# A change to a kernel

A Trainium2 kernel in raw Bass. Each change is traced through the code before it is run; then its result is given, and at the end why.

## The inputs

From the reference program:

~~~python
D_MODEL = 1024
BATCH = 1
SEQ = 256
DEPTH = 1
POOL_WINDOWS = (2, 4, 8, 16)
POOL_GROUPS = 4
POOL_GROUP_DIM = 128
POOL_WIDTH = POOL_GROUPS * POOL_GROUP_DIM
SB_HEADS = 8
SB_HEAD_DIM = 64
SB_WIDTH = SB_HEADS * SB_HEAD_DIM
Q_BLOCK = 128
IN_COLS = POOL_WIDTH + 3 * SB_WIDTH + 2 * D_MODEL
N_EXPERTS = 32
TOP_K = 4
D_EXPERT = D_MODEL
SWIGLU_LIMIT = 7.0
SWIGLU_ALPHA = 1.702
EXPERT_BLOCK = 256
EPS = 1e-6
kernel_name = "hybrid_pool_stickbreaking_moe_block"
_drawn_inputs = setup_inputs
def setup_inputs(seed: int = 0) -> dict:
    key = jax.random.key(seed)
    ks = jax.random.split(key, 20)
    f32 = jnp.float32
    nrm = lambda k, shape, fan_in: jax.random.normal(k, shape, f32) * (fan_in ** -0.5)
    L = DEPTH
    return {
        "x": jax.random.normal(ks[0], (BATCH, SEQ, D_MODEL), f32),
        "norm1_g": 1.0 + 0.05 * jax.random.normal(ks[1], (L, D_MODEL), f32),
        "w_in": nrm(ks[2], (L, D_MODEL, IN_COLS), D_MODEL),
        "q_norm_g": 1.0 + 0.05 * jax.random.normal(ks[3], (L, SB_HEAD_DIM), f32),
        "k_norm_g": 1.0 + 0.05 * jax.random.normal(ks[4], (L, SB_HEAD_DIM), f32),
        "w_pool_grp": nrm(ks[5], (L, POOL_GROUPS, POOL_GROUP_DIM, POOL_GROUP_DIM), POOL_GROUP_DIM),
        "pool_scale": 1.0 + 0.1 * jax.random.normal(ks[6], (L, POOL_WIDTH), f32),
        "w_pool_up": nrm(ks[7], (L, POOL_WIDTH, D_MODEL), POOL_WIDTH),
        "w_attn_up": nrm(ks[8], (L, SB_WIDTH, D_MODEL), SB_WIDTH),
        "w_out": nrm(ks[9], (L, D_MODEL, D_MODEL), D_MODEL),
        "norm2_g": 1.0 + 0.05 * jax.random.normal(ks[10], (L, D_MODEL), f32),
        "w_router": nrm(ks[11], (L, D_MODEL, N_EXPERTS), D_MODEL),
        "b_router": 0.01 * jax.random.normal(ks[12], (L, N_EXPERTS), f32),
        "w_gate_up": nrm(ks[13], (L, N_EXPERTS, D_MODEL, 2 * D_EXPERT), D_MODEL),
        "b_gate_up": 0.01 * jax.random.normal(ks[14], (L, N_EXPERTS, 2 * D_EXPERT), f32),
        "w_down": nrm(ks[15], (L, N_EXPERTS, D_EXPERT, D_MODEL), D_EXPERT),
        "b_down": 0.01 * jax.random.normal(ks[16], (L, N_EXPERTS, D_MODEL), f32),
    }
def setup_inputs(seed=0):
    import zlib
    import numpy as np
    out = dict(_drawn_inputs(seed))
    spreads = {}
    factors = {'b_router': 3.474, 'b_gate_up': 8.0, 'b_down': 8.0, 'q_norm_g': 3.04}
    for name, (base, spread) in spreads.items():
        noise = np.random.default_rng([zlib.crc32(name.encode()), seed]).standard_normal(out[name].shape)
        drawn = base * np.exp(spread * noise) if base else spread * noise
        out[name] = __import__('jax').numpy.asarray(drawn.astype(out[name].dtype))
    for name, factor in factors.items():
        out[name] = (out[name] * factor).astype(out[name].dtype)
    return out
~~~

## The kernel

This version passes the check below. Parts that the changes do not touch are left out, as marked.

~~~python
from contextlib import ExitStack
import concourse.bass as bass
from concourse import mybir
P = 128
ALU = mybir.AluOpType
ACT = mybir.ActivationFunctionType
F32 = mybir.dt.float32
F32R = mybir.dt.float32r
BF16 = mybir.dt.bfloat16
I32 = mybir.dt.int32
U32 = mybir.dt.uint32
AX_X = mybir.AxisListType.X
WINDOWS = (2, 4, 8, 16)
TOP_K = 4
LIMIT = 7.0
ALPHA = 1.702
EPS = 1e-6
FAR = 1000.0
TAKEN = 3.0e38
MASKED = -1.0e30
def hybrid_block_kernel(nc, x, norm1_g, w_in, q_norm_g, k_norm_g, w_pool_grp, pool_scale, w_pool_up,
                        w_attn_up, w_out, norm2_g, w_router, b_router, w_gate_up, b_gate_up, w_down,
                        b_down, out):
    D = x.shape[2]
    S = x.shape[1]
    T = S // P
    KD = D // P
    E = w_router.shape[2]
    HD = q_norm_g.shape[1]
    HEADS = w_attn_up.shape[1] // HD
    PAIRS = HEADS // 2
    G = len(WINDOWS)
    BLK = 512
    FH = D // 2
    SLOTS = 64
    MAX_OVER = S * TOP_K // SLOTS
    ITEMS = E + MAX_OVER
    COLS = ITEMS + 2
    NSLOT = 2 * KD
    NDOWN = KD // 2
    NGATE = KD // 2
    PAD = max(WINDOWS)
    EARLY = 5
# ... lines 44 to 47 left out
    with ExitStack() as ctx:
        def sb(name, shape, dt=F32):
            return ctx.enter_context(nc.sbuf_tensor(name, shape, dt))
        def sem(name):
            return ctx.enter_context(nc.semaphore(name))
# ... lines 53 to 63 left out
        iota64 = sb("iota64", [P, SLOTS])
        ones_bf = sb("ones_bf", [P, P], BF16)
        below_bf = sb("below_bf", [P, P], BF16)
        cols = sb("cols", [P, 24])
        router_w = sb("router_w", [P, KD, E])
# ... lines 69 to 89 left out
        NRAW, NHI, BW = 5, 2, KD * BLK
        HW = BW // 2
        HI_AT, PR_AT = 6, 5
        def buffer(name, at, dt):
            return nc.alloc_sbuf_tensor_at(name, [P, BW], dt, offset=ring_at + at * BW * 4)
# ... lines 95 to 120 left out
        UW = PAD + S
# ... lines 122 to 172 left out
        bank = [ctx.enter_context(nc.psum_tensor(f"bank{i}", [P, 512], F32)) for i in range(8)]
        acc, (glu_b, lin_b, y_b, t_b) = bank[0:4], bank[4:8]
        s_x = [sem(f"x_loaded{t}") for t in range(T)]
        s_small, s_rw = sem("small_loaded"), sem("gains_loaded")
        s_g1, s_cols2 = sem("first_gains_loaded"), sem("all_cols_ready")
        s_bias = sem("biases_loaded")
        BLOCKS = ["q", "k", "v", "u", "gp0", "gp1", "pool_up", "ga0", "ga1", "attn_up", "out0", "out1"]
# ... lines 180 to 185 left out
        s_dve, s_dve2 = sem("dve_order"), sem("dve_loop_order")
# ... lines 187 to 230 left out
        NROWS = ROW_K + 1
        UNITS = [("u", 0), ("u", 1), ("gp0", 0), ("gp0", 1), ("mix", 0), ("mix", 1), ("gp1", 0), ("gp1", 1)] \
            + [("pool_up", j) for j in range(4)] + [("ga0", 0), ("ga0", 1), ("ga1", 0), ("ga1", 1)] \
            + [("attn_up", j) for j in range(4)]
        STEP = {0: 0, 1: 1, 2: 2, 3: 3, 6: 4, 7: 5}
# ... lines 236 to 248 left out
        BOTH, ONE, TWO = slice(0, 2), slice(0, 1), slice(1, 2)
        HI_OF = {0: (4, BOTH), 3: (5, ONE), 5: (5, TWO), 6: (6, BOTH), 8: (7, BOTH), 10: (8, ONE), 12: (8, TWO),
                 13: (9, ONE), 14: (9, TWO), 15: (10, ONE), 16: (10, TWO), 18: (11, ONE)}
        LO_OF = {0: (4, BOTH), 3: (5, ONE), 5: (5, TWO), 6: (6, BOTH), 9: (7, ONE), 10: (7, TWO), 11: (8, ONE),
                 13: (8, TWO), 14: (9, ONE), 15: (9, TWO), 17: (10, ONE)}
        FIRST_CHUNKS = [slice(0, 1), slice(1, 2)] + [slice(k, k + 2) for k in range(2, KD, 2)]
        def pieces(b):
            if b == 0:
                return [(ks.start * BLK, (ks.stop - ks.start) * BLK, i + 1) for i, ks in enumerate(FIRST_CHUNKS)]
            before = 1 + KD // 2 + 2 * (b - 1)
            return [(i * HW, HW, before + i + 1) for i in range(2)]
        def unit_wait(eng, n):
            eng.wait_ge(s_ev, n + 1)
        PROJ = (6, 2, 4)
        TR = (0, 6)
        def xT_of(k):
            return bank[5][:, 0:S] if k == 0 else bank[k // 2][:, (k % 2) * S:(k % 2 + 1) * S]
        def head_bank(h):
            return 2 * (h // 2 % 3) + h % 2
        SLOT = ((4, 5, 6, 7, 8, 9, 10, 11), (0, 1, 12, 13, 2, 3, 14, 15))
        IN_ROWS = [s // 2 for s in (8, 10) + SLOT[1][::2]]
        LOADS = [[1 + (c in IN_ROWS) for c in range(NSLOT // 2)],
                 [1 + (c in IN_ROWS or c in (SLOT[0][0] // 2, SLOT[0][2] // 2)) for c in range(NSLOT // 2)]]
        @block.sync
        def _(sp):
# ... lines 274 to 295 left out
            sp.dma_start(router_w[:], w_router[0].rearrange("(k p) e -> p k e", p=P)).then_inc(s_small, 16)
            sp.dma_start(router_b[:], b_router[0:1, :].to_broadcast([P, E])).then_inc(s_small, 16)
            with nc.allow_non_contiguous_dma(reason="one gain per partition and chunk, 4 KB in all"):
                sp.dma_start(pair_gain[:].rearrange("p (c j) -> p c j", j=2),
# ... lines 300 to 306 left out
            def gate_to(half, c):
                s = SLOT[half][2 * c]
                return gate_ring[:, s:s + 2, :].rearrange("p j n -> p (j n)"), s_gl[s // 2]
            def load_gate(e, half, c):
                dst, done = gate_to(half, c)
                sp.dma_start(dst, w_gate_up[0, e, 2 * c * P:2 * (c + 1) * P, :].rearrange("(p j) n -> p (j n)", j=2)) \
                  .then_inc(done, 16)
            def load_gate_at(e, half, c):
                dst, done = gate_to(half, c)
                sp.dma_start(dst, w_gate_up[0, bass.ds(e, 1), 2 * c * P:2 * (c + 1) * P, :]
                             .rearrange("a (p j) n -> p (a j n)", j=2)).then_inc(done, 16)
            def down_to(c):
                return down_ring[:, c].rearrange("p j n -> p (j n)")
            def load_down(e, c):
                sp.dma_start(down_to(c), w_down[0, e, 2 * c * P:2 * (c + 1) * P, :]
                             .rearrange("(p j) n -> p (j n)", j=2)).then_inc(s_dl[c], 16)
            def down_src(e, c):
                return w_down[0, bass.ds(e, 1), 2 * c * P:2 * (c + 1) * P, :] \
                    .rearrange("a (p j) n -> p (a j n)", j=2)
# ... lines 326 to 329 left out
            def load_gate_rows(e, s, j):
                half = 0 if s in SLOT[0] else 1
                c = SLOT[half].index(s) // 2
                sp.dma_start(gate_ring[:, s, :],
                             w_gate_up[0, e, 2 * c * P:2 * (c + 1) * P, :].rearrange("(p j) n -> p j n", j=2)[:, j]) \
                  .then_inc(s_gl[s // 2], 16)
# ... lines 336 to 388 left out
            def item(n):
                return sp.value_load(item_table[0:1, bass.ds(n, 1)], min_val=0, max_val=E - 1)
            def gate_of(e, previous, half):
                for c in range(NGATE):
                    sp.wait_ge(s_gu, previous * (2 * KD) + (half * KD + 2 * c + 2))
                    load_gate_at(e, half, c)
            def down_of(e, previous, half):
                for c in range(NDOWN):
                    sp.wait_ge(s_du, previous * (2 * NDOWN) + ((half + 1) * NDOWN + c + 1))
                    sp.dma_start(down_to(c), down_src(e, c)).then_inc(s_dl[c], 16)
# ... lines 399 to 414 left out
        def _(pool):
            order = [0]
            def link(ins):
                order[0] += 1
                ins.then_inc(s_pool, 1)
                pool.wait_ge(s_pool, order[0])
            consts = [0]
            def const(ins):
                consts[0] += 1
                ins.then_inc(s_const, 1)
                pool.wait_ge(s_const, consts[0])
            def select(view, compare, fill, mult=1, step=-1, base=0, n=P):
                return nc.gpsimd.affine_select(out=view, in_=view, compare_op=compare, fill=fill, base=base,
                                               pattern=[[step, n]], channel_multiplier=mult)
            def power(dst, src, n):
                return nc.gpsimd.tensor_tensor(dst, src, tiny[:, 6:7].to_broadcast([P, n]), ALU.pow)
            link(nc.gpsimd.memset(ident[:], 0.0))
            const(select(ident[:], ALU.not_equal, 1.0))
# ... lines 433 to 439 left out
            const(nc.gpsimd.memset(minus, -1.0))
            const(nc.gpsimd.memset(ones_bf[:], 1.0))
            link(nc.gpsimd.memset(below_bf[:], 1.0))
            const(select(below_bf[:], ALU.is_gt, 0.0, mult=-1, step=1))
            const(nc.gpsimd.iota(iota64[:], pattern=[[1, SLOTS]], base=int(FAR), channel_multiplier=0,
                                 allow_small_or_imprecise_dtypes=True))
            link(nc.gpsimd.memset(item_sel[:], 0.0))
            for part in range(3):
# ... lines 448 to 463 left out
            const(nc.gpsimd.iota(o_j, pattern=[[1, MAX_OVER]], base=0, channel_multiplier=0,
                                 allow_small_or_imprecise_dtypes=True))
            const(nc.gpsimd.iota(o_e, pattern=[[0, 1]], base=0, channel_multiplier=1,
                                 allow_small_or_imprecise_dtypes=True))
            const(nc.gpsimd.memset(o_neg, -float(SLOTS)))
            pool.wait_ge(s_mean, 5)
            power(tiny[:, 5:6], tiny[:, 3:4], 1).then_inc(s_rstd, 1)
            pool.wait_ge(s_rstd, 5)
        N_CONST = 15
        @block.scalar
        def _(act):
# ... lines 475 to 478 left out
            for r, src in ((ROW_Q, q_norm_g), (ROW_K, k_norm_g)):
                act.dma_start(rows[r:r + 1, :].rearrange("o (h d) -> o h d", d=HD),
                              src.unsqueeze(1).to_broadcast([1, 2, HD])).then_inc(s_rw, 16)
            act.wait_ge(s_const, 1)
            nc.scalar.activation(tiny[:, 10:11], ident[:, 0:1], ACT.Copy)
            def split(b, which=slice(0, None)):
                for lo, n, number in pieces(b)[which]:
                    h = lo // HW
                    if b >= NHI:
                        act.wait_ge(*used(b - NHI, h))
                    if b == 0:
                        act.wait_ge(s_block0[number - 1], 16)
                    else:
                        act.wait_ge(s_load[b % NRAW][h], 16 * ((b if b % NRAW else b - NRAW) // NRAW) + 16)
                    nc.scalar.activation(w_hi[b % NHI][:, lo:lo + n], raw[b % NRAW][:, lo:lo + n], ACT.Copy) \
                        .then_inc(s_hi, 1)
# ... lines 495 to 592 left out
            def rounded(t):
                for n in range(2):
                    nc.scalar.activation(parts[:, t, n * FH:(n + 1) * FH], x1[:, t, n * FH:(n + 1) * FH], ACT.Copy,
                                         scale=tiny[:, 4 + t:5 + t]).then_inc(s_p1, 1)
            def rounded_rest(t, n):
                act.wait_ge(s_rest, 2 * t + n + 1)
                nc.scalar.activation(parts[:, t, D + n * FH:D + (n + 1) * FH], rest[t][:, n * FH:(n + 1) * FH],
                                     ACT.Copy).then_inc(s_p1, 1)
            def x1_back(t):
                for n in range(2):
                    nc.scalar.activation(acc[2 * t + n][:], x1[:, t, n * FH:(n + 1) * FH], ACT.Copy).then_inc(s_back, 1)
# ... lines 604 to 638 left out
            act.wait_ge(s_tab, 1)
            nc.scalar.activation(o_T, t_b[0:E, :].rearrange("p (a n) -> p a n", n=P), ACT.Copy).then_inc(s_oTT, 1)
            act.wait_ge(s_glu, 1)
            nc.scalar.activation(sig, glu, ACT.Sigmoid, scale=ALPHA).then_inc(s_sig, 1)
# ... lines 643 to 674 left out
        def _(dve):
            order = [0]
            def link(ins):
                order[0] += 1
                ins.then_inc(s_dve, 1)
                dve.wait_ge(s_dve, order[0])
            def tt(o, a, b, op):
                return nc.vector.tensor_tensor(o, a, b, op)
            def mean(n, view, width):
                nc.vector.tensor_scalar(view[0], view[1], 1.0 / width, EPS, ALU.mult, ALU.add).then_inc(s_mean, 1)
# ... lines 685 to 694 left out
            def split(b, which=slice(0, None)):
                for lo, n, number in pieces(b)[which]:
                    dve.wait_ge(s_hi, number)
                    tt(w_lo[b % NRAW][:, lo:lo + n], raw[b % NRAW][:, lo:lo + n], w_hi_f[b % NHI][:, lo:lo + n],
                       ALU.subtract).then_inc(s_lo, 1)
# ... lines 700 to 721 left out
            for n, dst in enumerate((qn, kn)):
# ... lines 723 to 737 left out
                for t in range(T):
                    tt(dst[:, t].rearrange("p (h d) -> p h d", d=HD),
                       bank[PROJ[n] + t][:].rearrange("p (h d) -> p h d", d=HD),
                       v[:, t * HEADS:(t + 1) * HEADS].unsqueeze(2).to_broadcast([P, HEADS, HD]), ALU.mult) \
                        .then_inc(s_qkn, 1)
                if n == 0:
# ... lines 744 to 757 left out
            for v in (uT, sumA, sumB):
                link(nc.vector.memset(v[:, :, 0:PAD], 0.0))
            def bias_rest(count, stage, part):
                dve.wait_ge(s_cast, count)
                tt(stage, stage, part, ALU.subtract).then_inc(s_left, 1)
            def window_means():
                for g, w in enumerate(WINDOWS):
                    s = (sumA, sumB)[g % 2][:, g]
                    link(tt(s[:, 0:PAD], s[:, PAD:2 * PAD], inv_count[:, g, :], ALU.mult))
                    nc.vector.scalar_tensor_tensor(out=uT[:, g, 2 * PAD:], in0=s[:, 2 * PAD:], scalar=1.0 / w,
                                                   in1=uT[:, g, 2 * PAD:], op0=ALU.mult, op1=ALU.subtract)
                    link(tt(uT[:, g, PAD:2 * PAD], s[:, 0:PAD], uT[:, g, PAD:2 * PAD], ALU.subtract))
                nc.vector.memset(tiny[:, 7:8], 0.0).then_inc(s_dT, 1)
            def merged_rest(j):
                dve.wait_ge(s_mhi, j + 1)
                dve.wait_ge(s_mf, j + 1)
                tt(act_in[:, 1, 2 * j:2 * j + 2, :], gate_p[:, 2 * j:2 * j + 2, :],
                   carve(act_f[:, 0, :], 2 * j * S, 2, S), ALU.subtract).then_inc(s_mrg, 1)
            for n, (name, j) in enumerate(UNITS):
# ... lines 777 to 797 left out
                both = bank[6 + n % 2][:].rearrange("p (a n) -> p a n", n=S)
                scale = rstd_rows.unsqueeze(1).to_broadcast([P, 2, S])
                if name == "u":
                    dve.wait_ge(s_unit, n + 1)
# ... lines 802 to 856 left out
            def add_x(n, t):
                dve.wait_ge(s_wo, 2 * n + t + 1)
                return tt(x1[:, t, n * FH:(n + 1) * FH], acc[2 * t + n][:], x_sb[:, t, n * FH:(n + 1) * FH], ALU.add)
            def mean_square(t):
                dve.wait_ge(s_sumsq, 7 + t)
                mean(3 + t, (tiny[:, 2 + t:3 + t], tiny[:, t:t + 1]), D)
            def router_in(t):
                dve.wait_ge(s_hnT, t + 1)
                tt(hT[:, 0:KD // 2, t * P:(t + 1) * P], bank[4 + 2 * t][:].rearrange("p (a n) -> p a n", n=P),
                   cols[:, ROW_G2:ROW_G2 + KD // 2].unsqueeze(2).to_broadcast([P, KD // 2, P]), ALU.mult) \
                    .then_inc(s_hT2, 1)
            def remainder(t, n):
                dve.wait_ge(s_p1, 4 * t + n + 1)
                cut = slice(n * FH, (n + 1) * FH)
                nc.vector.scalar_tensor_tensor(out=rest[t][:, cut], in0=x1[:, t, cut], scalar=tiny[:, 4 + t:5 + t],
                                               in1=parts[:, t, cut], op0=ALU.mult, op1=ALU.subtract) \
                    .then_inc(s_rest, 1)
            def third_part(t, n):
                dve.wait_ge(s_p1, 4 * t + n + 3)
                tt(parts[:, t, 2 * D + n * FH:2 * D + (n + 1) * FH], rest[t][:, n * FH:(n + 1) * FH],
                   parts[:, t, D + n * FH:D + (n + 1) * FH], ALU.subtract).then_inc(s_parts, 1)
            def top(t):
                dve.wait_ge(s_lg, t + 1)
                dve.wait_ge(s_rstd, 4 + t)
                link(nc.vector.scalar_tensor_tensor(out=r_lg[:, t, 0:E], in0=bank[4 + 2 * t][:, 0:E],
                                                    scalar=tiny[:, 4 + t:5 + t], in1=router_b[:], op0=ALU.mult,
                                                    op1=ALU.add))
                link(nc.vector.max(r_top[:, t], r_lg[:, t, 0:E]))
                link(nc.vector.memset(r_top[:, t, TOP_K:], -TAKEN))
            def chosen(t):
                link(nc.vector.match_replace(out=r_left[:, t], in_to_replace=r_top[:, t], in_values=r_lg[:, t],
                                             imm_value=TAKEN))
                tt(r_sel[:, t], r_left[:, t, 0:E], r_lg[:, t, 0:E], ALU.not_equal).then_inc(s_sel, 1)
            def selector(half, col, signal):
                nc.vector.tensor_copy(sel_item[:, half, :], item_sel[:, col].to_broadcast([3 * E, SLOTS])) \
                    .then_inc(signal, 1)
            dve.wait_ge(s_const, 11)
# ... lines 894 to 919 left out
            dve.wait_ge(s_cnt, 1)
            link(nc.vector.scalar_tensor_tensor(out=pos_item[:, :, 0:E], in0=t_b[:, 0:T * E].rearrange("p (t e) -> p t e", e=E),
                                                scalar=FAR, in1=r_sel, op0=ALU.add, op1=ALU.mult))
            def places(at):
                tt(place_bf.rearrange("p t (j s) -> p t j s", s=SLOTS),
                   iota64[:].unsqueeze(1).unsqueeze(1).to_broadcast([P, T, 2, SLOTS]),
                   pos_item[:, :, at].unsqueeze(3).to_broadcast([P, T, 2, SLOTS]), ALU.is_equal).then_inc(s_onehot, 1)
            def gated(at):
                tt(place_g.rearrange("p t (j s) -> p t j s", s=SLOTS),
                   place_bf.rearrange("p t (j s) -> p t j s", s=SLOTS),
                   gate_item[:, :, at].unsqueeze(3).to_broadcast([P, T, 2, SLOTS]), ALU.mult).then_inc(s_place, 1)
            def evacuate_gather(r, banks=(t_b, y_b)):
                src = banks[r][:].rearrange("p (a n) -> p a n", n=P)
                g = pair_gain[:, 4 * r:4 * r + 4].unsqueeze(2).to_broadcast([P, 4, P])
                tt(hT_items[:, 4 * r:4 * r + 4, :], src, g, ALU.mult).then_inc(s_gev, 1)
            for t, done in ((0, s_hot), (1, s_onehot)):
                tt(place_bf[:, t].rearrange("p (j s) -> p j s", s=SLOTS),
                   iota64[:].unsqueeze(1).to_broadcast([P, 2, SLOTS]),
                   pos_item[:, t, 0:2].unsqueeze(2).to_broadcast([P, 2, SLOTS]), ALU.is_equal).then_inc(done, 1)
            third_part(1, 0)
            third_part(1, 1)
            tt(r_p, r_lg[:, :, 0:E], r_top[:, :, 0:1].to_broadcast([P, T, E]), ALU.subtract).then_inc(s_soft, 1)
            dve.wait_ge(s_gps, 1)
            dve.wait_ge(s_g2, 16)
# ... lines 944 to 949 left out
            evacuate_gather(1)
            tt(gate_item[:, :, 0:E], r_p, r_s[:, 0:T].unsqueeze(2).to_broadcast([P, T, E]), ALU.mult) \
                .then_inc(s_gates, 1)
            dve.wait_ge(s_gates, 1)
# ... lines 954 to 983 left out
            def pair(i, span):
                for half in range(2):
# ... lines 986 to 1002 left out
                    dve.wait_ge(s_aps, n1)
                    nc.vector.tensor_copy(actT, t_b[:].rearrange("p (a n) -> p a n", n=P)).then_inc(s_actT, 1)
                    if half == 0:
                        selector(1, span(2 * i + 1, 1), s_selb)
# ... lines 1007 to 1014 left out
            for half in range(2):
# ... lines 1016 to 1034 left out
                dve.wait_ge(s_aps, n1)
                nc.vector.tensor_copy((actT, actT_odd)[half], t_b[:].rearrange("p (a n) -> p a n", n=P)) \
                    .then_inc(s_actT, 1)
                if half == 0:
# ... lines 1039 to 1056 left out
            for half in range(2):
# ... lines 1058 to 1070 left out
                dve.wait_ge(s_aps, n1)
                nc.vector.tensor_copy((actT, actT_odd)[half], t_b[:].rearrange("p (a n) -> p a n", n=P)) \
                    .then_inc(s_actT, 1)
            for t in range(T):
                dve.wait_ge(s_sum, t + 1)
                nc.vector.tensor_copy(out_sb[:, 2 * t], acc[2 * t][:]).then_inc(s_outv, 1)
        @block.tensor
        def _(pe):
            def mm(o, lhsT, rhs, start):
                return nc.tensor.matmul(o, lhsT, rhs, start=start, stop=True, skip_group_check=True)
            def run_idle(to, count):
                for _ in range(count):
                    mm(to[:, 0:P], ident[:], ident[:], True)
            def run_beside(count):
                for _ in range(count):
                    mm(t_b[:, P:2 * P], ident[:], ident[:], False)
            pe.wait_ge(s_const, 1)
            run_idle(bank[7], 6)
            for t in range(T):
                pe.wait_ge(s_x[t], 16)
                for k in range(KD):
                    last = nc.tensor.transpose(xT_of(k)[:, t * P:(t + 1) * P], x_sb[:, t, k * P:(k + 1) * P], ident[:])
                    if t == T - 1 and (k == 0 or k % 2):
                        last.then_inc(s_xT, 1)
                if t == 0:
                    pe.wait_ge(s_g1, 16)
                    nc.tensor.transpose(bank[4][:, 0:KD], rows[0:KD], ident[0:KD, 0:KD]).then_inc(s_rows, 1)
            run_idle(bank[7], 3)
            def mm3(o, stat, mov, start):
                mm(o, stat[0], mov[0], start)
                mm(o, stat[0], mov[1], False)
                return mm(o, stat[1], mov[0], False)
            def weights(b, h, at, n):
                at = 2 * at + h * n if b == 0 else at + h * HW
                return w_hi[b % NHI][:, at:at + n], w_lo[b % NRAW][:, at:at + n]
            def acts(k, cols_at=0, n=S):
                return act_in[:, 0, k, cols_at:cols_at + n], act_in[:, 1, k, cols_at:cols_at + n]
            def wait_split(b, h):
                pe.wait_ge(s_lo, pieces(b)[h][2])
            HB = BLK // 2
            def project_first(banks):
                for k in range(KD):
                    pe.wait_ge(s_hT, k + 1)
                    if k < 2 or k % 2 == 0:
                        pe.wait_ge(s_lo, k + 1 if k < 2 else k // 2 + 2)
                    for t in range(T):
                        for h in range(2):
                            last = mm3(banks[t][:, h * HB:(h + 1) * HB], acts(k, t * P, P), weights(0, h, k * HB, HB),
                                       k == 0 and h == 0)
                            if k == KD - 1 and h == 0 and t == 0:
                                last.then_inc(s_first, 1)
                        if k == KD - 1:
                            last.then_inc(s_proj, 1)
            def project(b, banks, ready, done, between=None):
                for t, k in [(t, k) for k in range(KD) for t in range(T)]:
                    if t == 0:
                        ready(k)
                        if k == 0:
                            wait_split(b, 0)
                    last = mm3(banks[t][:, 0:HB], acts(k, t * P, P), weights(b, 0, k * HB, HB), k == 0)
                last.then_inc(s_first, 1)
                if between:
                    between()
                for t in range(T):
                    for k in range(KD):
                        if t == 0 and k == 0:
                            wait_split(b, 1)
                        last = mm3(banks[t][:, HB:BLK], acts(k, t * P, P), weights(b, 1, k * HB, HB), False)
                    last.then_inc(done, 1)
            def wide(o, b, t, after={}):
                o = o[:].rearrange("p (h n) -> p h n", h=2)
                hi = w_hi[b % NHI][:].rearrange("p (h x) -> p h x", h=2)
                lo = w_lo[b % NRAW][:].rearrange("p (h x) -> p h x", h=2)
                for k in range(KD):
                    if t == 0 and k == 0:
                        wait_split(b, 0)
                        wait_split(b, 1)
                    last = mm3(o, acts(k, t * P, P), (hi[:, :, k * HB:(k + 1) * HB], lo[:, :, k * HB:(k + 1) * HB]),
                               k == 0)
                    if k in after:
                        after[k]()
                return last
            def no_wait(k):
                pass
            def merged_there(k):
                if k % 2 == 0:
                    pe.wait_ge(s_mrg, k // 2 + 1)
            def transposed(src, b, count):
                pe.wait_ge(s_qkn, count)
                for a in range(PAIRS):
                    for t in range(T):
                        last = nc.tensor.transpose(
                            bank[b + a // 2][:, (a % 2) * S + t * P:(a % 2) * S + (t + 1) * P],
                            src[:, t, a * P:(a + 1) * P], ident[:])
                last.then_inc(s_tr, 1)
            project_first(bank[PROJ[0]:PROJ[0] + T])
            def spread():
                pe.wait_ge(s_diag, 1)
                pe.wait_ge(s_const, 5)
                pe.wait_ge(s_rw, 16 * 4)
                mm(bank[1][:, 0:S], minus, rstd_diag, True)
                nc.tensor.transpose(bank[1][:, S:S + NROWS], rows[0:NROWS], ident[0:NROWS, 0:NROWS]) \
                    .then_inc(s_spread, 1)
            project(1, bank[PROJ[1]:PROJ[1] + T], no_wait, s_proj, spread)
            pe.wait_ge(s_spreadv, 1)
            transposed(qn, TR[0], T)
            wide(bank[PROJ[2]], 2, 0).then_inc(s_proj, 1)
            wide(bank[PROJ[2] + 1], 2, 1, {2: lambda: transposed(kn, TR[1], 2 * T)}).then_inc(s_proj, 1)
            pe.wait_ge(s_const, 7)
            pe.wait_ge(s_qk, 4)
            for n, (name, j) in enumerate(UNITS):
                t = STEP.get(n, -1)
                if t == 2:
                    pe.wait_ge(s_vn, T)
                if 0 <= t - 2 < PAIRS:
                    pe.wait_ge(s_prob, 2 * (t - 2) + 2)
                    for key in range(T):
                        for half in range(2):
                            h = 2 * (t - 2) + half
                            o = bank[head_bank(h)][half * HD:(half + 1) * HD, :]
                            last = mm(o[:, key * P:S], vn[:, key, h * HD:(h + 1) * HD],
                                      attn_prob[:, half, key * S:(key + 1) * S - key * P], key == 0)
                            if key == T - 1:
                                last.then_inc(s_o, 1)
                if 0 <= t < PAIRS:
                    if t >= 3:
                        pe.wait_ge(s_oT, 2 * (t - 3) + 2)
                    heads = [(bank[head_bank(2 * t + half)], slice(half * HD, (half + 1) * HD)) for half in range(2)]
                    for o, r in heads:
                        mm(o[:, 0:S], kT[r, t, 0:P], qT[r, t, :], True)
                    for o, r in heads:
                        mm(o[:, S:S + P], kT[r, t, P:S], qT[r, t, P:S], False)
                    for o, r in heads:
                        mm(o[:, 0:P], ident_bf, mask_bf, False)
                        mm(o[:, S:S + P], ident_bf, mask_bf, False).then_inc(s_z, 1)
                if 0 <= t - 1 < PAIRS:
                    for h in (2 * (t - 1), 2 * (t - 1) + 1):
                        pe.wait_ge(s_sp, h + 1)
                        o = bank[head_bank(h)]
                        mm(o[:, 0:S + P], from_key_r[:], sp_hi[:, h % 2], False)
                        mm(o[:, 0:S + P], from_key_r[:], sp_lo[:, h % 2], False)
                        mm(o[:, P:S], minus, spos[:, h % 2, S:S + P], False).then_inc(s_acc, 1)
                if n >= 2:
                    unit_wait(pe, n - 2)
                o = bank[6 + n % 2]
                for half in range(2):
                    dst = o[:, half * S:(half + 1) * S]
                    if name == "mix":
                        if n == 4 and half == 0:
                            pe.wait_ge(s_dT, 1)
                            pe.wait_ge(s_small, 16 * 3)
                        last = mm(dst, grp_w[:, 2 * j + half, :], uT[:, 2 * j + half, PAD:], half == 0)
                        continue
                    b = BLOCKS.index(name)
                    if name in ("pool_up", "attn_up"):
                        which = name == "attn_up"
                        if j == 0 and half == 0:
                            pe.wait_ge(s_oT, HEADS) if which else unit_wait(pe, 5)
                        if j % 2 == 0 and half == 0:
                            wait_split(b, j // 2)
                        for k in range(G):
                            last = mm3(dst, weights(b, j // 2, k * FH + (j % 2 * 2 + half) * P, P),
                                       (mix_in[:, int(which), 0, k, :], mix_in[:, int(which), 1, k, :]),
                                       half == 0 and k == 0)
                        continue
                    if half == 0:
                        wait_split(b, j)
                    for k in range(KD):
                        last = mm3(dst, weights(b, j, k * HB + half * P, P), acts(k), half == 0 and k == 0)
                last.then_inc(s_unit, 1)
            def x1_transposed(t):
                pe.wait_ge(s_x1, t + 1)
                for k in range(KD):
                    last = nc.tensor.transpose(bank[4 + 2 * t + k // 4][:, (k % 4) * P:(k % 4 + 1) * P],
                                               x1[:, t, k * P:(k + 1) * P], ident[:])
                last.then_inc(s_hnT, 1)
            def router(t, ks):
                for k in ks:
                    if k == 0:
                        pe.wait_ge(s_hT2, t + 1)
                    if k >= KD // 2:
                        pe.wait_ge(s_hT3, t * (KD // 2) + k - KD // 2 + 1)
                    last = mm(bank[4 + 2 * t][:, 0:E], hT[:, k, t * P:(t + 1) * P], router_w[:, k, :], k == 0)
                if k == KD - 1:
                    last.then_inc(s_lg, 1)
            project(BLOCKS.index("out0"), [acc[0], acc[2]], merged_there, s_wo)
            b = BLOCKS.index("out1")
            wide(acc[1], b, 0).then_inc(s_wo, 1)
            for h in range(2):
                for k in range(KD):
                    last = mm3(acc[3][:, h * HB:(h + 1) * HB], acts(k, P, P), weights(b, h, k * HB, HB),
                               h == 0 and k == 0)
                if h == 0:
                    last.then_inc(s_first, 1)
                    x1_transposed(0)
            last.then_inc(s_wo, 1)
            router(0, range(0, KD // 2))
            x1_transposed(1)
            router(0, range(KD // 2, KD))
            router(1, range(KD))
            pe.wait_ge(s_sel, 1)
            mm(t_b[:, 0:E], below_bf[:], r_sel[:, 0], True)
            mm(t_b[:, E:2 * E], ones_bf[:], r_sel[:, 0], False)
            def bias(to, half, table, at):
                for c in range(2):
                    mm(to[c * SLOTS:(c + 1) * SLOTS, :], sel_item[:, half, :], table[:, at + c * FH:at + (c + 1) * FH],
                       True)
            pe.wait_ge(s_bready, 1)
            pe.wait_ge(s_sela, 1)
            pe.wait_ge(s_sr, 1)
            bias(glu_b, 0, bias_up, 0)
            bias(lin_b, 0, bias_up, D)
            run_beside(2)
            pe.wait_ge(s_sel, T)
            mm(t_b[:, E:2 * E], below_bf[:], r_sel[:, 1], False).then_inc(s_cnt, 1)
            def gather(r, ready=None, banks=(t_b, y_b)):
                o = banks[r]
                first = True
                for t in range(T):
                    for part in range(3):
                        if ready:
                            ready(r, t, part)
                        for k in range(4 * r, 4 * r + 4):
                            lo = part * D + k // 2 * 2 * P
                            last = mm(o[:, (k % 4) * P:(k % 4 + 1) * P],
                                      parts[:, t, lo + k % 2:lo + 2 * P:2], place_bf[:, t, :], first)
                            first = False
                last.then_inc(s_gps, 1)
            def part_there(r, t, part):
                if part == 0:
                    if r == 0:
                        pe.wait_ge((s_hot, s_onehot)[t], 1)
                    pe.wait_ge(s_p1, 4 * t + r + 1)
                elif part == 1:
                    pe.wait_ge(s_p1, 4 * t + r + 3)
                else:
                    pe.wait_ge(s_parts, 2 * t + r + 1)
            run_idle(y_b, 3)
            gather(0, part_there)
            gather(1, part_there)
            def by_expert():
                pe.wait_ge(s_gev, 1)
                pe.wait_ge(s_gates, 1)
                for t in range(T):
                    nc.tensor.transpose(t_b[0:E, t * P:(t + 1) * P], pos_item[:, t, 0:E], ident[:])
                    last = nc.tensor.transpose(t_b[0:E, (T + t) * P:(T + t + 1) * P], gate_item[:, t, 0:E], ident[:])
                last.then_inc(s_tab, 1)
            def expert_counts():
                pe.wait_ge(s_gev, 2)
                for t in range(T):
                    last = mm(y_b[0:E, 0:MAX_OVER], r_sel[:, t], ones_bf[:, 0:MAX_OVER], t == 0)
                last.then_inc(s_tab, 1)
            def blocks_before():
                pe.wait_ge(s_tabv, 1)
                mm(y_b[0:1, 128:129], o_neg[:, 0:1], o_cnt[:, 0:1], False)
                mm(y_b[0:E, 64:64 + MAX_OVER], below_bf[0:E, 0:E], o_cbf, False).then_inc(s_tab, 1)
            def over_items():
                pe.wait_ge(s_tabv, 2)
                pe.wait_ge(s_oTT, 1)
                for t in range(T):
                    v = y_b[:, 256 + t * MAX_OVER:256 + (t + 1) * MAX_OVER]
                    mm(v, o_T[:, t, :], o_sel[:, 0], t == 0)
                    mm(v, o_neg, o_blk, False)
                    mm(y_b[:, 256 + (T + t) * MAX_OVER:256 + (T + t + 1) * MAX_OVER], o_T[:, T + t, :], o_sel[:, 0],
                       False)
                mm(y_b[0:1, 192:192 + MAX_OVER], o_neg[:, 0:1], o_sel[:, 1], False).then_inc(s_tab, 1)
            def combine():
                for t in range(T):
                    for n in range(2):
                        yield mm(acc[2 * t + n][:], place_T[:, t, :], y_pair[:, n * FH:(n + 1) * FH], False)
            def gate_up(i, half, ks, after={}, first=False):
                for k in ks:
                    s = SLOT[half][k]
                    if half == 0 and k % 4 == 0:
                        pe.wait_ge(s_gev, 2 * i + (k // 4 + 1))
                    if k % 2 == 0:
                        if first:
                            pe.wait_ge(s_gl[s // 2], 16 * LOADS[0][s // 2])
                        else:
                            pe.wait_ge(s_gl[s // 2], 16 * i + 16 * LOADS[1][s // 2])
                    for b, m in ((glu_b, 0), (lin_b, 1)):
                        for c in range(2):
                            lo = m * D + c * FH
                            last = mm(b[c * SLOTS:(c + 1) * SLOTS, :], hT_items[:, k, half * SLOTS:(half + 1) * SLOTS],
                                      gate_ring[:, s, lo:lo + FH], False)
                    last.then_inc(s_gu, 1)
                    if k in after:
                        after[k]()
            def act_transposed(n1):
                pe.wait_ge(s_actr, n1)
                for c in range(FH // P):
                    lo = c // 2 * 2 * P
                    last = nc.tensor.transpose(t_b[:, c * P:(c + 1) * P], lin[:, lo + c % 2:lo + 2 * P:2], ident[:])
                last.then_inc(s_aps, 1)
            def down(to, src, weight, ks):
                for k in ks:
                    f0 = (k // 4) * SLOTS
                    w = weight(k)
                    for c in range(2):
                        last = mm(to[c * SLOTS:(c + 1) * SLOTS, :], src[:, k % 4, f0:f0 + SLOTS],
                                  w[:, k // 2, k % 2, c * FH:(c + 1) * FH], False)
                    if k % 2:
                        last.then_inc(s_du, 1)
            def pair(i):
                for half in range(2):
                    n0 = 2 * i + half
                    slots = slice(half * SLOTS, (half + 1) * SLOTS)
                    if half == 0:
                        pe.wait_ge(s_sela, i + 1)
                    else:
                        pe.wait_ge(s_selb, i + 1)
                    pe.wait_ge(s_sr, n0 + 1)
                    for c in range(2):
                        for b, m in ((glu_b, 0), (lin_b, 1)):
                            lo = m * D + c * FH
                            mm(b[c * SLOTS:(c + 1) * SLOTS, :], sel_item[:, half, :], bias_up[:, lo:lo + FH], True)
                    for k in range(KD):
                        s = SLOT[half][k]
                        if half == 0 and k % 4 == 0:
                            pe.wait_ge(s_gev, 2 * i + k // 4 + 1)
                        if k % 2 == 0:
                            pe.wait_ge(s_gl[s // 2], 16 * i + 16 * LOADS[1][s // 2])
                        for b, m in ((glu_b, 0), (lin_b, 1)):
                            for c in range(2):
                                lo = m * D + c * FH
                                last = mm(b[c * SLOTS:(c + 1) * SLOTS, :], hT_items[:, k, slots],
                                          gate_ring[:, s, lo:lo + FH], False)
                        last.then_inc(s_gu, 1)
                    if half == 0:
                        pe.wait_ge(s_y, 2 * i)
                        for last in combine():
                            pass
                        last.then_inc(s_comb, 1)
                        pe.wait_ge(s_place, i + 1)
                        for t in range(T):
                            last = nc.tensor.transpose(y_b[:, t * P:(t + 1) * P], place_g[:, t], ident[:])
                        last.then_inc(s_ptp, 1)
                    else:
                        pe.wait_ge(s_place, i + 2)
                        gather(0)
                        pe.wait_ge(s_y, 2 * i + 1)
                        gather(1)
                        pe.wait_ge(s_gev, 2 * i + 3)
                    pe.wait_ge(s_actr, n0 + 1)
                    for c in range(FH // P):
                        lo = c // 2 * 2 * P
                        last = nc.tensor.transpose(t_b[:, c * P:(c + 1) * P], lin[:, lo + c % 2:lo + 2 * P:2], ident[:])
                    last.then_inc(s_aps, 1)
                    if half == 0:
                        pe.wait_ge(s_pt, i + 1)
                    else:
                        pe.wait_ge(s_gev, 2 * i + 4)
                    for c in range(2):
                        mm(y_b[c * SLOTS:(c + 1) * SLOTS, :], sel_item[:, half, :], bias_down[:, c * FH:(c + 1) * FH],
                           True)
                    pe.wait_ge(s_actT, n0 + 1)
                    for k in range(KD):
                        if k % 2 == 0:
                            pe.wait_ge(s_dl[k // 2], 32 * i + 16 * (half + (0 if k < NDOWN else 1)))
                        f0 = (k // 4) * SLOTS
                        for c in range(2):
                            last = mm(y_b[c * SLOTS:(c + 1) * SLOTS, :], actT[:, k % 4, f0:f0 + SLOTS],
                                      down_ring[:, k // 2, k % 2, c * FH:(c + 1) * FH], False)
                        if k % 2:
                            last.then_inc(s_du, 1)
            def first_even(k):
                if k % 2 == 0:
                    pe.wait_ge(s_dl[k // 2], 16)
                return down_ring
            def first_odd(k):
                if k == 0:
                    pe.wait_ge(s_early, 16 * (NDOWN // 2))
                if k >= NDOWN and k % 2 == 0:
                    pe.wait_ge(s_dl[k // 2], 32)
                return early_down if k < NDOWN else down_ring
            gate_up(0, 0, range(KD), {3: by_expert, 4: expert_counts, 5: blocks_before}, first=True)
            pe.wait_ge(s_selb, 1)
            pe.wait_ge(s_sr, 2)
            bias(glu_b, 1, bias_up, 0)
            bias(lin_b, 1, bias_up, D)
            gate_up(0, 1, range(0, KD // 4), {0: over_items}, first=True)
            gate_up(0, 1, range(KD // 4, KD // 4 + 1), first=True)
            pe.wait_ge(s_place, 1)
            pe.wait_ge(s_ids, 1)
            for t in range(T):
                last = nc.tensor.transpose(y_b[:, t * P:(t + 1) * P], place_g[:, t], ident[:])
            last.then_inc(s_ptp, 1)
            gate_up(0, 1, range(KD // 4 + 1, KD // 2), first=True)
            act_transposed(1)
            gate_up(0, 1, range(KD // 2, KD), first=True)
            pe.wait_ge(s_pt, 1)
            bias(y_b, 0, bias_down, 0)
            pe.wait_ge(s_actT, 1)
            down(y_b, actT, first_even, range(0, KD * 3 // 4))
            act_transposed(2)
            down(y_b, actT, first_even, range(KD * 3 // 4, KD))
            pe.wait_ge(s_place, 2)
            pe.wait_ge(s_sr, 3)
            gather(0, banks=(glu_b, lin_b))
            gather(1, banks=(glu_b, lin_b))
            pe.wait_ge(s_y, 1)
            bias(y_b, 1, bias_down, 0)
            pe.wait_ge(s_actT, 2)
            down(y_b, actT_odd, first_odd, range(KD))
            pe.wait_ge(s_gev, 4)
            pe.wait_ge(s_back, 2 * T)
            pe.wait_ge(s_table, 1)
            final = pe.value_load(item_table[0:1, COLS:COLS + 1], min_val=E // 2 - 1, max_val=ITEMS // 2 - 1)
            with pe.Fori(1, final) as i:
                pair(i)
            def combine_one(half, y, t):
                places = (place_T, place_S) if half == 0 else (place_S, place_T)
                for n in range(2):
                    slots = slice(n * SLOTS, (n + 1) * SLOTS)
                    last = mm(acc[2 * t + n][:], places[n][slots, t, :], y[slots, :], False)
                return last
            def last_down(half):
                def weight(k):
                    if k % 2 == 0:
                        pe.wait_ge(s_dl[k // 2], 32 * final + 16 * (half + (0 if k < NDOWN else 1)))
                    return down_ring
                return weight
            n1 = 2 * final + 1
            pe.wait_ge(s_sela, final + 1)
            pe.wait_ge(s_sr, n1)
            bias(glu_b, 0, bias_up, 0)
            bias(lin_b, 0, bias_up, D)
            gate_up(final, 0, range(KD))
            pe.wait_ge(s_y, 2 * final)
            for ins in combine():
                pass
            ins.then_inc(s_comb, 1)
            pe.wait_ge(s_place, final + 1)
            pe.wait_ge(s_swapped, 1)
            for t in range(T):
                nc.tensor.transpose(y_b[:, t * P:(t + 1) * P], place_g[:, t], ident[:])
                last = nc.tensor.transpose(y_b[:, (T + t) * P:(T + t + 1) * P], place_gs[:, t], ident[:])
            last.then_inc(s_ptp, 1)
# ... lines 1509 to 1533 left out
_INS = ["x", "norm1_g", "w_in", "q_norm_g", "k_norm_g", "w_pool_grp", "pool_scale", "w_pool_up", "w_attn_up",
        "w_out", "norm2_g", "w_router", "b_router", "w_gate_up", "b_gate_up", "w_down", "b_down"]
def kernel(**inputs):
# ... lines 1537 to 1539 left out
    from concourse.bass_utils import run_bass_kernel_spmd as _run
    nc = _bacc.Bacc("TRN2", target_bir_lowering=False, num_devices=1, dynamic_dma_scratch_size=1024)
    arrays, args = {}, []
    for name in _INS:
        a = _np.ascontiguousarray(inputs[name])
        arrays[f"in_{name}_dram"] = a
        args.append(nc.dram_tensor(f"in_{name}_dram", a.shape, _mybir.dt.from_np(a.dtype),
                                   kind="ExternalInput").ap())
    out = nc.dram_tensor("out_0_dram", inputs["x"].shape, _mybir.dt.float32, kind="ExternalOutput").ap()
# ... lines 1549 to 1552 left out
~~~

## The check

Each version is built for the chip and then run in the instruction-level simulator with its race detector on. The run must end, and the outputs must be finite and agree with the reference within bounds. A version can fail by a data race, a semaphore race, a deadlock, NaN or inf, wrong values, a read of memory that it has not written, or a refusal by the build. The simulator fills memory that was never written with NaN and refuses most reads of bytes that still belong to an earlier tile.

## Change 1, to the kernel above

~~~diff
--- before.py
+++ after.py
@@ -1271,6 +1271,9 @@
             pe.wait_ge(s_sel, 1)
             mm(t_b[:, 0:E], below_bf[:], r_sel[:, 0], True)
             mm(t_b[:, E:2 * E], ones_bf[:], r_sel[:, 0], False)
+            def run_wide(count):
+                for _ in range(count):
+                    mm(y_b[:], below_bf[:], ones_bf[:].unsqueeze(1).to_broadcast([P, KD // 2, P]), True)
             def bias(to, half, table, at):
                 for c in range(2):
                     mm(to[c * SLOTS:(c + 1) * SLOTS, :], sel_item[:, half, :], table[:, at + c * FH:at + (c + 1) * FH],
@@ -1280,7 +1283,7 @@
             pe.wait_ge(s_sr, 1)
             bias(glu_b, 0, bias_up, 0)
             bias(lin_b, 0, bias_up, D)
-            run_beside(2)
+            run_wide(3)
             pe.wait_ge(s_sel, T)
             mm(t_b[:, E:2 * E], below_bf[:], r_sel[:, 1], False).then_inc(s_cnt, 1)
             def gather(r, ready=None, banks=(t_b, y_b)):
@@ -1305,7 +1308,7 @@
                     pe.wait_ge(s_p1, 4 * t + r + 3)
                 else:
                     pe.wait_ge(s_parts, 2 * t + r + 1)
-            run_idle(y_b, 3)
+            run_wide(2)
             gather(0, part_there)
             gather(1, part_there)
             def by_expert():
~~~

### Trace

1. The diff, in order.
 - Hunk 1 defines `run_wide(count)`. Each trip is one matmul into `y_b[:]` with stationary `below_bf[:]`, moving `ones_bf` broadcast to [P, KD//2, P], and start True.
 - Hunk 2 replaces `run_beside(2)`, which wrote `t_b[:, P:2P]`, with `run_wide(3)`. It sits between the first bias matmuls and `pe.wait_ge(s_sel, T)`.
 - Hunk 3 replaces `run_idle(y_b, 3)` with `run_wide(2)`, just before `gather(0, part_there)`.
 - No semaphore increment or wait changes.

2. Sizes. D=1024, so KD=8 and the moving operand is 4*128 = 512 columns of bf16. The output is [128, 512] fp32 = 2048 bytes, one bank, which is the limit the Trainium skill's PSUM page gives for one matmul. Both inputs are bf16 in SBUF. The output is 2-D and the moving operand 3-D, while `wide` reshapes its output to match. Element counts agree (512 and 512). Whether the builder demands equal ranks is not shown, so a small refusal risk stays.

3. Who wrote the operands? Pool writes `ones_bf` and `below_bf` under `const`/`link`. `mm(t_b[:, 0:E], below_bf[:], r_sel[:, 0], True)` and its `ones_bf` neighbour read the same buffers earlier on this queue. The PE has passed `s_const >= 7`. The memset of `ones_bf` and the select of `below_bf` are followed by the `iota64` const and others; the exact numbers fall partly in left-out lines. These reads have the same ordering as the two matmuls just above.

4. Which bank is `y_b`? `acc, (glu_b, lin_b, y_b, t_b) = bank[0:4], bank[4:8]` gives glu_b=4, lin_b=5, y_b=6, t_b=7. Router logits use `bank[4 + 2 * t][:, 0:E]`: bank 4 for t=0 and bank 6 for t=1. So `router(1, range(KD))` leaves the second token tile's logits in `y_b[:, 0:32]`, and its k=7 matmul raises s_lg to 2.

5. Who reads those logits? DVE's `top(1)` waits s_lg >= 2 and s_rstd >= 5, then reads `in0=bank[4 + 2 * t][:, 0:E]`, bank 6. `chosen(1)` follows from `r_lg[:, 1]` and raises s_sel. The wait that proves both tiles chosen is `pe.wait_ge(s_sel, T)`, with T=2.

6. Where does `run_wide(3)` stand against it? PE order is `router(1)`, wait s_sel >= 1, two t_b matmuls, waits s_bready 1, s_sela 1, s_sr 1, eight bias matmuls into banks 4 and 5, three writes over all of bank 6, and only then wait s_sel >= 2. At s_sel = 1 only one `chosen` has finished. With tile 0 first, `top(1)` may still be ahead of or inside its read of bank 6.

7. Could another wait close this? s_sela is raised by a `selector` copy that reads `item_sel`, not bank 6. `dve.wait_ge(s_const, 11)` stands right before the left-out lines, so the place of that `selector` copy relative to `top(1)` is unseen. The first increments of s_bready and s_sr are also unseen. The eight bias matmuls need only banks 4 and 5 and the selector, so nothing printed requires any of the three to follow `top(1)`. The removed `run_beside(2)` wrote bank 7, which is not the logits bank; the old `run_idle(y_b, 3)` stood after s_sel >= 2. No printed line orders the new write behind the DVE read.

8. Effect of the overlap. With start True, each trip overwrites columns 0:32 with counts from a triangular matrix, so late logits would be replaced. The PSUM page also calls a TensorE write against a VectorE read of one bank and quadrant a collision. All four quadrants are covered.

9. Removal of `run_beside`. It signalled nothing and touched t_b columns 128:256. The next matmul uses t_b[:, 32:64] with start False, accumulating onto the `ones_bf` partial; bits there were set by the matmul of the same bank. Losing the filler leaves that sum unchanged.

10. The second site. `run_wide(2)` comes after s_sel >= 2, so `top(1)` has finished with bank 6. `gather(1)` then begins in y_b with start True and clears the bank's bits; MATMULs complete in program order per the TensorE page. Columns 0:512 are all rewritten by the four k slices, and filler values do not survive. This site closes.

11. Weighing. The fault met first is the write of bank 6 by `run_wide(3)` against `top(1)`'s read, with s_sel >= 2 only afterwards. It depends on left-out DVE lines not placing `top(1)` before the s_sela, s_bready or s_sr signals. A rank refusal is a lesser possibility. The forecast is a data race on bank 6.

Verdict before the run: it fails with a data race (chance of passing: 24 in 100).

### Result

The version failed with a data race.

~~~text
PsumBankConflict: PSUM bank conflict (core 0): DVE READ(bank6) and the earlier PE WRITE(bank6) both use PSUM bank 6, partitions 0-31, and nothing orders them: the earlier instruction is PE instruction #1241 and engine DVE is only synchronized with PE instructions through #1232.
Prior Instruction I-3107 :  PE Matmult out=[dt.float32@bank6_set:[[512, 128], [1, 512]]] in=[dt.bfloat16@ones_bf_set:[[128, 128], [0, 4], [1, 128]], dt.bfloat16@below_bf_set:[[128, 128], [1, 128]]] start_tensor_calc=True stop_tensor_calc=True tile_size=(128, 128) tile_position=(0, 0) 
Current Instruction I-1530 : DVE TensorScalarPtr wait:S[rstd_done]>=5 out=[dt.float32@area_m_set+5796:[[7360, 128], [1, 32]]] in=[dt.float32@bank6_set:[[512, 128], [1, 32]], dt.float32@tiny_set+5:[[48, 128], [1, 1]], dt.float32@router_b_set:[[32, 128], [1, 32]]] op0=AluOpType.mult reverse0=False op1=AluOpType.add reverse1=False apply_transpose=False is_tensor_scalar_addr=False is_scalar_tensor_tensor=True is_tensor_tensor_scan=False negate_second_output=False  update:S[dve_order]++1
~~~

## Trying a fix

Steps 4 to 6 found this: PE #1241, a `run_wide(3)` trip, writes bank 6, while `top(1)`'s read is synchronized only through #1232. The filler needs a bank whose readers on other engines are ordered against it; `t_b` past column P, in the removed filler's bank with start False, keeps the counts.

~~~diff
--- before.py
+++ after.py
@@ -1272,7 +1272,7 @@
             mm(t_b[:, 0:E], below_bf[:], r_sel[:, 0], True)
             mm(t_b[:, E:2 * E], ones_bf[:], r_sel[:, 0], False)
-            def run_wide(count):
+            def run_wide(to, blocks, count, start):
                 for _ in range(count):
-                    mm(y_b[:], below_bf[:], ones_bf[:].unsqueeze(1).to_broadcast([P, KD // 2, P]), True)
+                    mm(to, below_bf[:], ones_bf[:].unsqueeze(1).to_broadcast([P, blocks, P]), start)
             def bias(to, half, table, at):
                 for c in range(2):
@@ -1284,5 +1284,5 @@
             bias(glu_b, 0, bias_up, 0)
             bias(lin_b, 0, bias_up, D)
-            run_wide(3)
+            run_wide(t_b[:, P:4 * P], 3, 3, False)
             pe.wait_ge(s_sel, T)
             mm(t_b[:, E:2 * E], below_bf[:], r_sel[:, 1], False).then_inc(s_cnt, 1)
@@ -1309,5 +1309,5 @@
                 else:
                     pe.wait_ge(s_parts, 2 * t + r + 1)
-            run_wide(2)
+            run_wide(y_b[:], KD // 2, 2, True)
             gather(0, part_there)
             gather(1, part_there)
~~~

The early filler leaves bank 6 alone until `s_sel` reaches T. In bank 7 it writes columns 128 to 511, beside the counts, and start False clears no bits. The `s_hT3` waits likely cover the earlier readers of those columns, and `gather(0)` later starts the bank afresh. The second filler stands after `s_sel >= T`. The risk left is an unseen reader of bank 7, which is small because `run_beside` wrote there at the same point. Chance of passing: 92 in 100.

The patched version passed the check.

The run confirms the cure: the early filler leaves bank 6, at the price of 384 columns a trip for 512. It was not run on a chip. The forecast rests on left-out lines for the `s_hT3` readers. Moving the full-width call below `pe.wait_ge(s_sel, T)` would also order it, giving up that wait's filler.

## Why change 1 failed

The message gives what the check found: DVE's read and the earlier PE write both use bank 6, partitions 0-31, and nothing orders them. The PSUM page of the Trainium skill gives what it risks on the chip: a TensorE write and a VectorE read of one bank and quadrant at once raise `PSUM_COLLISION`. Before the change the early filler stayed in `t_b`, and the `y_b` filler stood after the wait for both tiles' selections. A chip would be exposed as well; a late read would also find counts in place of logits. No chip run shows it.

The trace in hindsight. The forecast was right. Steps 4 to 6 decided it, and the message names that pair of write and read. One count is false: steps 6 and 7 speak of eight bias matmuls, but `bias` issues two per call (`for c in range(2)`) and is called twice, so there are four. Step 7 is also wrong that they need only banks 4 and 5 and the selector: they read `bias_up` too. The verdict rests on neither point. Step 7 left open, for want of the left-out lines, whether s_sela, s_bready or s_sr orders `top(1)`; the result settles that none of them does. The rank doubt of step 2 is settled for the builder: the instruction was built with `[0, 4], [1, 128]` against a 2-D output. Step 10's clearing of the second site agrees with the patched version, which keeps the full-bank filler in `y_b` there and passed.

To carry over. When a filler matmul is added or retargeted, list which other engines still have to read or write any part of the destination bank in the quadrants that the filler writes, and check for each such access that either a wait proving it done stands before the filler on the PE queue, or the access itself waits for an increment on the filler or on a later matmul, as DVE's read of the counts in `t_b` does with `s_cnt`.
